# A change to a kernel

A Trainium2 kernel in Tile for eight cores. Each change is traced through the code before it is run; then its result is given, and at the end why.

## The inputs

From the reference program:

~~~python
D_MODEL = 1024
BATCH = 1
SEQ = 2048
DEPTH = 1
SSM_WIDTH = D_MODEL // 2
SSM_GROUP = 16
SSM_GROUPS = SSM_WIDTH // SSM_GROUP
SSM_STATE = 64
ATTN_HEADS = 8
ATTN_HEAD_DIM = 64
ATTN_WIDTH = ATTN_HEADS * ATTN_HEAD_DIM
Q_BLOCK = 128
LN_EPS = 1e-5
DEEPNORM_ALPHA = (2.0 * DEPTH) ** 0.25
DEEPNORM_BETA = (8.0 * DEPTH) ** -0.25
IN_SPLITS = (SSM_WIDTH, SSM_WIDTH, ATTN_WIDTH, ATTN_WIDTH, ATTN_WIDTH, ATTN_HEADS,
             ATTN_WIDTH, D_MODEL, D_MODEL)
IN_COLS = sum(IN_SPLITS)
kernel_name = "hybrid_s5_fox_gated_deepnorm"
~~~

The reference program's inputs, by name, type and shape, before any split over the cores:

~~~text
x: bfloat16 [1, 2048, 1024]
c: bfloat16 [1, 1024]
w_ada: bfloat16 [1, 1024, 3072]
b_ada: bfloat16 [1, 3072]
w_in: bfloat16 [1, 1024, 5128]
b_f: bfloat16 [1, 8]
lam_re: bfloat16 [1, 32, 64]
lam_im: bfloat16 [1, 32, 64]
log_dt: bfloat16 [1, 32]
ssm_b_re: bfloat16 [1, 32, 64, 16]
ssm_b_im: bfloat16 [1, 32, 64, 16]
ssm_c_re: bfloat16 [1, 32, 16, 64]
ssm_c_im: bfloat16 [1, 32, 16, 64]
ssm_d: bfloat16 [1, 512]
w_glu: bfloat16 [1, 512, 1024]
w_proj_ssm: bfloat16 [1, 512, 1024]
w_proj_attn: bfloat16 [1, 512, 1024]
w_out: bfloat16 [1, 1024, 1024]
ln_g: bfloat16 [1, 1024]
ln_b: bfloat16 [1, 1024]
~~~

## The kernel

This version passes the check below.

~~~python
import math
from contextlib import ExitStack
from concourse import bass, mybir
from concourse.masks import make_identity
F32 = mybir.dt.float32
BF = mybir.dt.bfloat16
ACT = mybir.ActivationFunctionType
OP = mybir.AluOpType
AX = mybir.AxisListType
S8 = ("core_a", "core_b", "hbm")
ALPHA = 2.0 ** 0.25
LN_EPS = 1e-5
MAGIC = 12582912.0
NEG = -1.0e30
GROUPS = [list(range(8))]
TWO_PI = 2 * math.pi * (1 - 2e-7)
def input_shard_spec():
    return {
        "w_ada": (None, None, S8),
        "b_ada": (None, S8),
        "lam_re": (None, S8, None),
        "lam_im": (None, S8, None),
        "log_dt": (None, S8),
        "ssm_b_re": (None, S8, None, None),
        "ssm_b_im": (None, S8, None, None),
        "ssm_c_re": (None, S8, None, None),
        "ssm_c_im": (None, S8, None, None),
        "ssm_d": (None, S8),
    }
def kernel(tc, ins, outs):
    nc = tc.nc
    st = ExitStack()
    with st:
        st.enter_context(nc.allow_non_contiguous_dma("small parameter loads"))
        st.enter_context(nc.allow_low_precision("bf16 compute"))
        st.enter_context(tc.manual_schedule())
        _body(tc, nc, ins, outs[0], st)
def _body(tc, nc, ins, out, st):
    V, A, G, T, SP = nc.vector, nc.scalar, nc.gpsimd, nc.tensor, nc.sync
    cst = st.enter_context(tc.sbuf_pool(name="cst", bufs=1))
    big = st.enter_context(tc.sbuf_pool(name="big", bufs=1))
    tmp = st.enter_context(tc.sbuf_pool(name="tmp", bufs=2))
    psm = st.enter_context(tc.psum_pool(name="psm", bufs=3))
    psx = st.enter_context(tc.psum_pool(name="psx", bufs=2))
    pss = st.enter_context(tc.psum_pool(name="pss", bufs=2))
    pso = st.enter_context(tc.psum_pool(name="pso", bufs=1))
    SZ = {F32: 4, BF: 2}
    cur = [0]
    place = {}
    def bt(name, shape, dt, at=None):
        n = SZ[dt]
        for d in shape[1:]:
            n *= d
        n = (n + 31) // 32 * 32
        if at is None:
            off = cur[0]
            cur[0] += n
        else:
            off = place[at[0]] + at[1]
        place[name] = off
        return big.tile(list(shape), dt, name=name, offset=off)
    def mm(shape=(128, 512), dt=F32):
        return psm.tile(list(shape), dt, name="mm", tag="mm")
    def ct(name, shape, dt=F32):
        return cst.tile(list(shape), dt, name=name)
    def sync_dep(later, earlier):
        tc.add_manual_dep(later.ins, earlier.ins.name,
                          mybir.DependencyInfo(mybir.DependencyClass.Sync, mybir.DependencyReason.DATA), reason="pace")
    modr = bt("modr", [16, 384], F32)
    qkr = bt("qkr", [128, 2, 8, 256], BF)
    vr = bt("vr", [128, 8, 132], BF)
    xdr = bt("xdr", [64, 8, 2, 256], BF)
    yr = bt("yr", [64, 8, 2, 256], BF)
    orv = [bt("orv0", [64, 8, 128], BF), bt("orv1", [64, 8, 128], BF)]
    x_sb = bt("x_sb", [128, 2, 1024], BF)
    wada = bt("wada", [128, 8, 384], BF)
    wqk = bt("wqk", [128, 8, 1024], BF)
    wxs0 = bt("wxs0", [128, 8, 512], BF)
    wvf = bt("wvf", [128, 8, 520], BF)
    wzs = bt("wzs", [128, 8, 512], BF)
    wza = bt("wza", [128, 8, 512], BF)
    wg = bt("wg", [128, 8, 2048], BF)
    zs = bt("zs", [128, 4, 256], BF)
    za = bt("za", [64, 8, 256], BF)
    gt = bt("gt", [128, 16, 256], BF)
    place["dead"] = cur[0]
    cur[0] += 8224
    qks = bt("qks", [64, 2, 8, 256], BF)
    shared = [modr[:], qkr[0:64], vr[:], xdr[:], yr[:], orv[0][:]]
    ccx = tc.collective(replica_groups=GROUPS, shared_outs=shared, sems=6)
    cc = ccx.__enter__()
    s_mod, s_qk, s_v, s_x, s_y, s_o = cc.sems
    cT = ct("cT", [128, 8], BF)
    SP.dma_start(out=cT[:], in_=ins["c"][0, :].rearrange("(p k) -> p k", k=8))
    wada_v = ins["w_ada"][0, :, :].rearrange("(p k) n -> p k n", k=8)
    A.dma_start(out=wada[:], in_=wada_v)
    onesb = ct("onesb", [128, 128], BF)
    V.memset(onesb[:], 1.0)
    warm = ct("warm", [1, 2])
    V.memset(warm[:], 0.0)
    A.activation(warm[:], warm[:], ACT.Tanh)
    lr = ct("lr", [128, 4], BF)
    li = ct("li", [128, 4], BF)
    ldt = ct("ldt", [128, 4], BF)
    G.dma_start(out=ldt[:], in_=ins["log_dt"][0, :].partition_broadcast(128))
    for h in range(2):
        G.dma_start(out=lr[h * 64:(h + 1) * 64, :], in_=ins["lam_re"][0, :, :].rearrange("g n -> n g"))
        G.dma_start(out=li[h * 64:(h + 1) * 64, :], in_=ins["lam_im"][0, :, :].rearrange("g n -> n g"))
    pid = nc.sync.partition_id()
    for b in range(2):
        SP.dma_start(out=x_sb[:, b, :], in_=ins["x"][0, bass.ds(pid * 128 + b * 1024, 128), :])
    bada = ct("bada", [1, 384], BF)
    SP.dma_start(out=bada[:], in_=ins["b_ada"][:, :])
    win = ins["w_in"][0].rearrange("(k p) n -> p k n", p=128)
    B1 = ct("B1", [128, 4, 16], BF)
    B2 = ct("B2", [128, 4, 16], BF)
    cnat = ct("cnat", [64, 2, 64], BF)
    d16 = ct("d16", [16, 4], BF)
    def param_loads():
        G.dma_start(out=B1[0:64], in_=ins["ssm_b_re"][0].rearrange("g n h -> n g h"))
        G.dma_start(out=B1[64:128], in_=ins["ssm_b_im"][0].rearrange("g n h -> n g h"))
        G.dma_start(out=B2[0:64], in_=ins["ssm_b_im"][0].rearrange("g n h -> n g h"))
        G.dma_start(out=B2[64:128], in_=ins["ssm_b_re"][0].rearrange("g n h -> n g h"))
        G.dma_start(out=cnat[:, 0, :], in_=ins["ssm_c_re"][0].rearrange("g h n -> (g h) n"))
        G.dma_start(out=cnat[:, 1, :], in_=ins["ssm_c_im"][0].rearrange("g h n -> (g h) n"))
        G.dma_start(out=d16[:], in_=ins["ssm_d"][0, :].rearrange("(g h) -> h g", g=4))
    def paced(o, i):
        d = SP.dma_start(out=o, in_=i)
        sync_dep(d, wl[-2])
        wl.append(d)
    identf = ct("identf", [128, 128])
    make_identity(nc, identf[:])
    ident = ct("ident", [128, 128], BF)
    G.tensor_copy(ident[:], identf[:])
    onesf = ct("onesf", [128, 128])
    V.memset(onesf[:], 1.0)
    sel8 = ct("sel8", [16, 8])
    G.affine_select(out=sel8[:], in_=onesf[0:16, 0:8], pattern=[[-2, 8]], compare_op=OP.is_ge, fill=0.0, base=0, channel_multiplier=1)
    G.affine_select(out=sel8[:], in_=sel8[:], pattern=[[2, 8]], compare_op=OP.is_ge, fill=0.0, base=1, channel_multiplier=-1)
    mhalf = ct("mhalf", [128, 2])
    V.memset(mhalf[:], -0.5)
    one0 = ct("one0", [1, 2], BF)
    V.memset(one0[:], 0.0)
    V.memset(one0[:, 0:1], 1.0)
    zb = ct("zb", [1, 272], BF)
    V.memset(zb[:], 0.0)
    qa = qkr[:, 0].rearrange("p r (b f) -> p b r f", b=2)
    ka = qkr[:, 1].rearrange("p r (b f) -> p b r f", b=2)
    kio = ct("kio", [128, 9])
    G.iota(kio[:], pattern=[[1, 9]], base=0, channel_multiplier=0, allow_small_or_imprecise_dtypes=True)
    cio = ct("cio", [128, 257])
    G.iota(cio[:], pattern=[[1, 257]], base=0, channel_multiplier=0, allow_small_or_imprecise_dtypes=True)
    V.memset(qkr[64:128], 0.0)
    def dummies(n):
        dmy = pso.tile([128, 260], F32, name="po", tag="po")
        for _ in range(n):
            T.matmul(dmy[:, 0:128], lhsT=onesb[:], rhs=onesb[:], start=True, stop=True)
    dummies(44)
    cf = ct("cf", [128, 8])
    A.activation(cf[:], cT[:], ACT.Tanh, scale=0.5)
    V.scalar_tensor_tensor(out=cf[:], in0=cf[:], scalar=1.0, in1=cT[:], op0=OP.add, op1=OP.mult)
    V.tensor_scalar(out=cf[:], in0=cf[:], scalar1=0.5, scalar2=None, op0=OP.mult)
    chl = ct("chl", [128, 8, 2], BF)
    V.tensor_copy(chl[:, :, 0], cf[:])
    V.tensor_tensor(out=chl[:, :, 1], in0=cf[:], in1=chl[:, :, 0], op=OP.subtract)
    tb = {}
    def frac(t, r):
        V.tensor_scalar(out=r, in0=t, scalar1=MAGIC, scalar2=MAGIC, op0=OP.add, op1=OP.subtract)
        V.tensor_tensor(out=t, in0=t, in1=r, op=OP.subtract)
    def tables():
        dt_ = ct("dt_", [128, 4])
        A.activation(dt_[:], ldt[:], ACT.Exp)
        a_ = ct("a_", [128, 4])
        V.tensor_tensor(out=a_[:], in0=lr[:], in1=dt_[:], op=OP.mult)
        tn = ct("tn", [128, 4])
        A.activation(tn[:], a_[:], ACT.Tanh, scale=0.5)
        f1 = ct("f1", [128, 4])
        rnd = ct("rnd", [128, 4, 9])
        ph = ct("ph", [128, 4, 9])
        V.scalar_tensor_tensor(out=f1[:], in0=li[:], scalar=1.0 / (2 * math.pi), in1=dt_[:], op0=OP.mult, op1=OP.mult)
        frac(f1[:], rnd[:, :, 0])
        V.tensor_tensor(out=ph[:], in0=f1[:].unsqueeze(2).to_broadcast([128, 4, 9]),
                        in1=kio[:].unsqueeze(1).to_broadcast([128, 4, 9]), op=OP.mult)
        frac(ph[:], rnd[:])
        yield
        em1 = ct("em1", [128, 4])
        V.tensor_scalar(out=em1[:], in0=tn[:], scalar1=-1.0, scalar2=1.0, op0=OP.mult, op1=OP.add)
        V.reciprocal(em1[:], em1[:])
        V.scalar_tensor_tensor(out=em1[:], in0=tn[:], scalar=2.0, in1=em1[:], op0=OP.mult, op1=OP.mult)
        cs = ct("cs", [128, 4, 9])
        V.tensor_scalar(out=cs[:], in0=ph[:], scalar1=0.25, scalar2=None, op0=OP.add)
        frac(cs[:], rnd[:])
        sinT = bt("sinT", [128, 4, 257], F32)
        cosT = bt("cosT", [128, 4, 257], F32)
        rT = bt("rT", [128, 4, 257], F32, at=("dead", 0))
        for g in range(4):
            V.tensor_scalar(out=sinT[:, g, :], in0=cio[:], scalar1=ph[:, g, 8:9], scalar2=None, op0=OP.mult)
        yield
        frac(sinT[:], rT[:])
        yield
        V.tensor_scalar(out=cosT[:], in0=sinT[:], scalar1=0.25, scalar2=None, op0=OP.add)
        frac(cosT[:], rT[:])
        yield
        shf = ct("shf", [128, 4])
        A.activation(shf[:], f1[:], ACT.Sin, scale=TWO_PI / 2)
        sn = ct("sn", [128, 4, 9])
        A.activation(sn[:], ph[:], ACT.Sin, scale=TWO_PI)
        A.activation(cs[:], cs[:], ACT.Sin, scale=TWO_PI)
        A.activation(sinT[:], sinT[:], ACT.Sin, scale=TWO_PI)
        A.activation(cosT[:], cosT[:], ACT.Sin, scale=TWO_PI)
        mg = ct("mg", [128, 4, 9])
        V.memset(mg[:, :, 0], 1.0)
        V.tensor_scalar(out=mg[:, :, 1], in0=em1[:], scalar1=1.0, scalar2=None, op0=OP.add)
        V.tensor_tensor(out=mg[:, :, 2], in0=mg[:, :, 1], in1=mg[:, :, 1], op=OP.mult)
        V.tensor_tensor(out=mg[:, :, 3:5], in0=mg[:, :, 1:3], in1=mg[:, :, 2:3].to_broadcast([128, 4, 2]), op=OP.mult)
        V.tensor_tensor(out=mg[:, :, 5:9], in0=mg[:, :, 1:5], in1=mg[:, :, 4:5].to_broadcast([128, 4, 4]), op=OP.mult)
        den = ct("den", [128, 4])
        t4 = ct("t4", [128, 4])
        V.tensor_tensor(out=den[:], in0=lr[:], in1=lr[:], op=OP.mult)
        V.tensor_tensor(out=t4[:], in0=li[:], in1=li[:], op=OP.mult)
        V.tensor_tensor(out=den[:], in0=den[:], in1=t4[:], op=OP.add)
        V.reciprocal(den[:], den[:])
        yield
        Pr = ct("Pr", [128, 4, 9])
        Pi = ct("Pi", [128, 4, 9])
        V.tensor_tensor(out=Pr[:], in0=mg[:], in1=cs[:], op=OP.mult)
        V.tensor_tensor(out=Pi[:], in0=mg[:], in1=sn[:], op=OP.mult)
        am1 = ct("am1", [128, 4])
        V.tensor_tensor(out=am1[:], in0=em1[:], in1=cs[:, :, 1], op=OP.mult)
        V.scalar_tensor_tensor(out=t4[:], in0=shf[:], scalar=-2.0, in1=shf[:], op0=OP.mult, op1=OP.mult)
        V.tensor_tensor(out=am1[:], in0=am1[:], in1=t4[:], op=OP.add)
        cr = ct("cr", [128, 4])
        ci = ct("ci", [128, 4])
        V.tensor_tensor(out=cr[:], in0=am1[:], in1=lr[:], op=OP.mult)
        V.tensor_tensor(out=t4[:], in0=Pi[:, :, 1], in1=li[:], op=OP.mult)
        V.tensor_tensor(out=cr[:], in0=cr[:], in1=t4[:], op=OP.add)
        V.tensor_tensor(out=cr[:], in0=cr[:], in1=den[:], op=OP.mult)
        V.tensor_tensor(out=ci[:], in0=Pi[:, :, 1], in1=lr[:], op=OP.mult)
        V.tensor_tensor(out=t4[:], in0=am1[:], in1=li[:], op=OP.mult)
        V.tensor_tensor(out=ci[:], in0=ci[:], in1=t4[:], op=OP.subtract)
        V.tensor_tensor(out=ci[:], in0=ci[:], in1=den[:], op=OP.mult)
        yield
        V.tensor_scalar(out=B2[0:64], in0=B2[0:64], scalar1=-1.0, scalar2=None, op0=OP.mult)
        X1 = ct("X1", [128, 4, 16])
        X2 = ct("X2", [128, 4, 16])
        X3 = ct("X3", [128, 4, 16])
        crb = cr[:].unsqueeze(2).to_broadcast([128, 4, 16])
        cib = ci[:].unsqueeze(2).to_broadcast([128, 4, 16])
        V.tensor_tensor(out=X1[:], in0=B1[:], in1=crb, op=OP.mult)
        V.tensor_tensor(out=X3[:], in0=B2[:], in1=cib, op=OP.mult)
        V.tensor_tensor(out=X1[:], in0=X1[:], in1=X3[:], op=OP.add)
        V.tensor_tensor(out=X2[:], in0=B2[:], in1=crb, op=OP.mult)
        V.tensor_tensor(out=X3[:], in0=B1[:], in1=cib, op=OP.mult)
        V.tensor_tensor(out=X2[:], in0=X2[:], in1=X3[:], op=OP.subtract)
        cn2 = ct("cn2", [64, 2, 128], BF)
        V.tensor_copy(cn2[:, 0, 0:64], cnat[:, 0, :])
        V.tensor_scalar(out=cn2[:, 0, 64:128], in0=cnat[:, 1, :], scalar1=-1.0, scalar2=None, op0=OP.mult)
        V.tensor_copy(cn2[:, 1, 0:64], cn2[:, 0, 64:128])
        V.tensor_scalar(out=cn2[:, 1, 64:128], in0=cnat[:, 0, :], scalar1=-1.0, scalar2=None, op0=OP.mult)
        yield
        def bk(t, lo, hi):
            return t[:, :, lo:hi].unsqueeze(3).to_broadcast([128, 4, hi - lo, 16])
        def bh(t):
            return t.unsqueeze(2).to_broadcast([128, 4, 8, 16])
        prd = bt("prd", [128, 4, 8, 16], F32, at=("wada", 0))
        prd2 = bt("prd2", [128, 4, 8, 16], F32, at=("wada", 2048))
        PrR = ct("PrR", [128, 4, 8])
        PiR = ct("PiR", [128, 4, 8])
        for s in range(8):
            G.tensor_copy(PrR[:, :, s], Pr[:, :, 7 - s])
            G.tensor_copy(PiR[:, :, s], Pi[:, :, 7 - s])
        WT = bt("WT", [128, 4, 15, 16], BF)
        V.memset(WT[:], 0.0)
        WTt = bt("WTt", [128, 4, 8, 16], BF)
        yield
        prdP = bt("prdP", [128, 4, 8, 16], F32, at=("dead", 4128))
        prdP2 = bt("prdP2", [128, 4, 8, 16], F32, at=("dead", 4128 + 2048))
        WTv = ((WT[:, :, 0:8, :], PrR, PiR, OP.add), (WTt[:], PiR, PrR, OP.subtract))
        for o, a, b2, op in WTv:
            V.tensor_tensor(out=prd[:], in0=bk(a, 0, 8), in1=bh(X1[:]), op=OP.mult)
            V.tensor_tensor(out=prd2[:], in0=bk(b2, 0, 8), in1=bh(X2[:]), op=OP.mult)
            V.tensor_tensor(out=o, in0=prd[:], in1=prd2[:], op=op)
            yield
        pc = psx.tile([128, 2, 64], BF, name="px", tag="px")
        for i in range(2):
            T.transpose(pc[:, i, :], cn2[:, i, :], ident[0:64, 0:64])
        dsel = ct("dsel", [16, 8, 16], BF)
        V.tensor_copy(dsel[:], ident[0:16, 0:16].unsqueeze(1).to_broadcast([16, 8, 16]))
        pd = psx.tile([128, 4], F32, name="px", tag="px")
        T.matmul(pd[:], lhsT=dsel[:].rearrange("p s h -> p (s h)"), rhs=d16[:], start=True, stop=True)
        C12 = ct("C12", [128, 2, 64], BF)
        V.tensor_copy(C12[:], pc[:])
        dsf = ct("dsf", [128, 4])
        V.tensor_copy(dsf[:], pd[:])
        tb.update(cosT=cosT, sinT=sinT, mg=mg, C12=C12, dsf=dsf)
        yield
        C1 = C12[:, 0, :].rearrange("p (g h) -> p g h", g=4)
        C2 = C12[:, 1, :].rearrange("p (g h) -> p g h", g=4)
        Gm = bt("Gm", [128, 4, 8, 16], BF)
        Gt = bt("Gt", [128, 4, 8, 16], BF)
        for o, x, y, op in ((Gm[:], C1, C2, OP.add), (Gt[:], C2, C1, OP.subtract)):
            G.tensor_tensor(out=prdP[:], in0=bk(Pr, 1, 9), in1=bh(x), op=OP.mult)
            G.tensor_tensor(out=prdP2[:], in0=bk(Pi, 1, 9), in1=bh(y), op=OP.mult)
            G.tensor_tensor(out=o, in0=prdP[:], in1=prdP2[:], op=op)
            yield
        tb.update(Gm=Gm, Gt=Gt, WT=WT, WTt=WTt)
    def tables2():
        WT, WTt, C12, dsf = tb["WT"], tb["WTt"], tb["C12"], tb["dsf"]
        WE = bt("WE", [128, 4, 2, 128], BF)
        MT = bt("MT", [128, 4, 128], BF)
        for g in range(4):
            pw = psx.tile([128, 2, 128], BF, name="px", tag="px")
            T.transpose(pw[:, 0, :], WT[:, g, 0:8, :].rearrange("p s h -> p (s h)"), ident[:])
            T.transpose(pw[:, 1, :], WTt[:, g].rearrange("p s h -> p (s h)"), ident[:])
            pl = psx.tile([128, 128], F32, name="px", tag="px")
            wflat = WT[:, g].rearrange("p s h -> p (s h)")
            for t in range(8):
                T.matmul(pl[:, t * 16:(t + 1) * 16], lhsT=wflat[:, (7 - t) * 16:(7 - t) * 16 + 128], rhs=C12[:, 0, g * 16:(g + 1) * 16],
                         start=True, stop=True)
            A.copy(WE[:, g], pw[:])
            V.scalar_tensor_tensor(out=MT[:, g, :], in0=identf[:], scalar=dsf[:, g:g + 1], in1=pl[:], op0=OP.mult, op1=OP.add)
            yield
        tb.update(WE=WE, MT=MT)
    tg1 = tables()
    def adv(g, n=1):
        for _ in range(n):
            next(g, None)
    adv(tg1, 1)
    pm = mm((2, 384))
    for k in range(8):
        T.matmul(pm[:], lhsT=chl[:, k, :], rhs=wada[:, k, :], start=(k == 0), stop=False)
    T.matmul(pm[:], lhsT=one0[:], rhs=bada[:], start=False, stop=True)
    dummies(110)
    mods = ct("mods", [2, 384])
    mcp = A.copy(mods[:], pm[:])
    wl = []
    for i in range(4):
        wl.append(SP.dma_start(out=wqk[:, 2 * i:2 * i + 2], in_=win[:, 2 * i:2 * i + 2, 1024:2048]))
        if i == 0:
            sync_dep(wl[0], mcp)
        if i >= 2:
            sync_dep(wl[i], wl[i - 2])
    bfb = ct("bfb", [128, 8], BF)
    SP.dma_start(out=bfb[:], in_=ins["b_f"][0, :].partition_broadcast(128))
    paced(wvf[:, 0:4], win[:, 0:4, 2048:2568])
    paced(wvf[:, 4:8], win[:, 4:8, 2048:2568])
    paced(wxs0[:, 0:4], win[:, 0:4, 0:512])
    paced(wxs0[:, 4:8], win[:, 4:8, 0:512])
    inc = cc.remote_dma_broadcast_einops(modr[:], mods[:], remote_sem=s_mod, repeat="R p f -> S (R p) f")
    cc.wait_inc(s_mod, inc, acquire=[modr[:]])
    zf = ct("zf", [128, 128])
    G.memset(zf[:], 0.0)
    mqk = ct("mqk", [128, 128], BF)
    G.affine_select(out=mqk[:], in_=zf[:], pattern=[[-1, 128]], compare_op=OP.is_ge, fill=NEG, base=0, channel_multiplier=1)
    mkq = ct("mkq", [128, 128], BF)
    G.affine_select(out=mkq[:], in_=zf[:], pattern=[[1, 128]], compare_op=OP.is_ge, fill=NEG, base=0, channel_multiplier=-1)
    triu = ct("triu", [128, 128])
    G.affine_select(out=triu[:], in_=onesf[:], pattern=[[1, 128]], compare_op=OP.is_ge, fill=0.0, base=0, channel_multiplier=-1)
    mv = ct("mv", [128, 2, 2])
    bst = ct("bst", [128, 2, 2, 6])
    for b in range(2):
        for c in range(2):
            V.bn_stats(bst[:, b, c, :], x_sb[:, b, c * 512:(c + 1) * 512])
        V.bn_aggr(mv[:, b, :], bst[:, b])
    rstd = ct("rstd", [128, 2])
    V.tensor_scalar(out=rstd[:], in0=mv[:, :, 1], scalar1=LN_EPS, scalar2=None, op0=OP.add)
    G.tensor_tensor(out=rstd[:], in0=rstd[:], in1=mhalf[:], op=OP.pow)
    param_loads()
    G.memset(qkr[64:65, 1], 1.0)
    nmr = ct("nmr", [128, 2])
    V.scalar_tensor_tensor(out=nmr[:], in0=mv[:, :, 0], scalar=-1.0, in1=rstd[:], op0=OP.mult, op1=OP.mult)
    nmhl = ct("nmhl", [128, 2, 2], BF)
    V.tensor_copy(nmhl[:, :, 0], nmr[:])
    V.tensor_tensor(out=nmhl[:, :, 1], in0=nmr[:], in1=nmhl[:, :, 0], op=OP.subtract)
    pnm = psx.tile([2, 256], F32, name="px", tag="px")
    for b in range(2):
        T.matmul(pnm[:, b * 128:(b + 1) * 128], lhsT=nmhl[:, b, :], rhs=ident[:], start=True, stop=True)
    nmrow = bt("nmrow", [2, 2, 256], BF, at=("qks", 1024))
    A.copy(nmrow[:], pnm[:].unsqueeze(1).to_broadcast([2, 2, 256]))
    dg = bt("dg", [128, 2, 2, 128], BF, at=("qks", 0))
    for b in range(2):
        V.tensor_scalar(out=dg[:, b, 0, :], in0=identf[:], scalar1=rstd[:, b:b + 1], scalar2=None, op0=OP.mult)
        V.scalar_tensor_tensor(out=dg[:, b, 1, :], in0=identf[:], scalar=rstd[:, b:b + 1], in1=dg[:, b, 0, :],
                               op0=OP.mult, op1=OP.subtract)
    pst = psx.tile([128, 512], F32, name="px", tag="px")
    pstv = pst[:, 0:24].rearrange("p (b r) -> p b r", b=3)
    for b in range(3):
        T.matmul(pstv[:, b, :], lhsT=modr[:, b * 128:(b + 1) * 128], rhs=sel8[:], start=True, stop=True)
    adv(tg1, 2)
    tl = ct("tl", [128, 24])
    shsc = ct("shsc", [128, 8])
    V.tensor_copy(tl[:].rearrange("p (r b) -> p b r", b=3), pstv)
    V.tensor_scalar(out=shsc[:], in0=tl[:, 8:16], scalar1=1.0, scalar2=None, op0=OP.add)
    ptr = [mm((128, 2, 256)) for _ in range(3)] + [psx.tile([128, 2, 256], F32, name="px", tag="px")]
    for kp in range(4):
        T.matmul(ptr[kp][:].rearrange("p i f -> p (i f)"), lhsT=onesb[0:2, :], rhs=nmrow[:].rearrange("p i f -> p (i f)"),
                 start=True, stop=False, skip_group_check=True)
    for kp in range(4):
        for i in range(2):
            k = kp * 2 + i
            for b in range(2):
                o = ptr[kp][:, i, b * 128:(b + 1) * 128]
                xb = x_sb[:, b, k * 128:(k + 1) * 128]
                last = i == 1 and b == 1
                T.matmul(o, lhsT=xb, rhs=dg[:, b, 0, :], start=False, stop=False, skip_group_check=True)
                T.matmul(o, lhsT=xb, rhs=dg[:, b, 1, :], start=False, stop=last, skip_group_check=True)
    eighth = bt("eighth", [16, 3, 128], F32, at=("wada", 4096))
    V.tensor_scalar(out=eighth[:], in0=sel8[:, 5:8].unsqueeze(2).to_broadcast([16, 3, 128]), scalar1=0.125, scalar2=None, op0=OP.mult)
    uT = bt("uT", [128, 8, 256], BF)
    u32 = bt("u32", [128, 8, 256], F32, at=("gt", 0))
    uL = bt("uL", [128, 8, 256], BF, at=("zs", 0))
    for dst in (uT, u32):
        for k in range(8):
            src = ptr[k // 2][:, k % 2, :]
            if (k // 2) % 2:
                V.tensor_scalar(out=dst[:, k, :], in0=src, scalar1=shsc[:, k:k + 1], scalar2=tl[:, k:k + 1], op0=OP.mult, op1=OP.add)
            else:
                A.activation(dst[:, k, :], src, ACT.Identity, scale=shsc[:, k:k + 1], bias=tl[:, k:k + 1])
    for kp in range(4):
        G.tensor_tensor(out=uL[:, 2 * kp:2 * kp + 2, :], in0=u32[:, 2 * kp:2 * kp + 2, :], in1=uT[:, 2 * kp:2 * kp + 2, :], op=OP.subtract)
    wxs = bt("wxs", [128, 8, 512], BF, at=("gt", 0))
    def wxs_perm(eng, k0, k1):
        for k in range(k0, k1):
            eng.tensor_copy(wxs[:, k, :].rearrange("p (j h g) -> p j g h", j=8, g=4),
                            wxs0[:, k, :].rearrange("p (j g h) -> p j g h", j=8, g=4))
    vs = bt("vs", [128, 8, 132], BF)
    G.memset(qkr[96:99, 0], 1.0)
    wxs_perm(V, 0, 8)
    adv(tg1, 7)
    for t in range(2):
        for hp in range(2):
            p = mm((128, 2, 256))
            for i in range(2):
                c0 = t * 512 + (hp * 2 + i) * 128
                for k in range(8):
                    T.matmul(p[:, i, :], lhsT=wqk[:, k, c0:c0 + 128], rhs=uT[:, k, :], start=(k == 0), stop=(k == 7))
            dst = qks[:, t, hp * 4:hp * 4 + 4, :].rearrange("p (a b) f -> p b a f", b=2)
            A.activation(dst[:, 0], p[0:64], ACT.Copy, scale=0.125 if t == 0 else 1.0)
            A.activation(dst[:, 1], p[64:128], ACT.Copy, scale=0.125 if t == 0 else 1.0)
    inc = cc.remote_dma_broadcast_einops(qkr[0:64], qks[:], remote_sem=s_qk, rearrange="R p t S f -> S p t R f")
    cc.wait_inc(s_qk, inc, acquire=[qkr[0:64]])
    paced(wzs[:, 0:4], win[:, 0:4, 512:1024])
    paced(wzs[:, 4:8], win[:, 4:8, 512:1024])
    fl = ct("fl", [128, 2, 8])
    for b in range(2):
        p = mm()
        pf = mm((128, 8))
        for k in range(8):
            T.matmul(p[:], lhsT=uT[:, k, b * 128:(b + 1) * 128], rhs=wvf[:, k, 0:512], start=(k == 0), stop=(k == 7))
            T.matmul(pf[:], lhsT=uT[:, k, b * 128:(b + 1) * 128], rhs=wvf[:, k, 512:520], start=(k == 0), stop=(k == 7))
        V.tensor_tensor(out=fl[:, b, :], in0=pf[:], in1=bfb[:], op=OP.add)
        A.copy(vs[:, :, b * 64:(b + 1) * 64], p[:].rearrange("p (h d) -> p h d", h=8))
    fa = ct("fa", [128, 2, 8])
    V.scalar_tensor_tensor(out=fa[:], in0=fl[:], scalar=-1.0, in1=fl[:], op0=OP.mult, op1=OP.max)
    A.activation(fa[:], fa[:], ACT.Exp, scale=-1.0)
    A.activation(fa[:], fa[:], ACT.Ln, bias=1.0)
    V.scalar_tensor_tensor(out=vs[:].bitcast(F32)[:, :, 64:66].rearrange("p h b -> p b h"), in0=fl[:], scalar=0.0, in1=fa[:],
                           op0=OP.min, op1=OP.subtract)
    inc = cc.remote_dma_broadcast_einops(vr[:], vs[:], remote_sem=s_v, rearrange="R p S f -> S p R f")
    cc.wait_inc(s_v, inc, acquire=[vr[:]])
    xs = bt("xs", [64, 4112], BF)
    xsv = xs[:, 0:4096].rearrange("p (r l f) -> p r l f", r=8, l=2)
    for jp in range(2):
        p = mm()
        for i in range(2):
            j = jp * 2 + i
            for k in range(8):
                T.matmul(p[:, i * 256:(i + 1) * 256], lhsT=wxs[:, k, j * 128:(j + 1) * 128], rhs=uT[:, k, :], start=(k == 0), stop=False)
                T.matmul(p[:, i * 256:(i + 1) * 256], lhsT=wxs[:, k, j * 128:(j + 1) * 128], rhs=uL[:, k, :], start=False, stop=(k == 7))
        x32 = bt("x32_%d" % jp, [128, 2, 256], F32, at=("dead", 2048 * jp))
        pv = p[:].rearrange("p (i c s) -> p i s c", i=2, s=8)
        A.copy(x32[:].rearrange("p i (s c) -> p i s c", s=8), pv)
        xo = xsv[:, 4 * jp:4 * jp + 4].rearrange("p (i h) l f -> p h i l f", h=2)
        for h in range(2):
            A.copy(xo[:, h, :, 0, :].rearrange("p i (s c) -> p i s c", s=8), pv[h * 64:h * 64 + 64])
        for h in range(2):
            V.tensor_tensor(out=xo[:, h, :, 1, :], in0=x32[h * 64:h * 64 + 64], in1=xo[:, h, :, 0, :], op=OP.subtract)
    inc = cc.remote_dma_broadcast_einops(xdr[:], xsv, remote_sem=s_x, rearrange="R p S l f -> S p R l f")
    cc.wait_inc(s_x, inc, acquire=[xdr[:]])
    paced(wza[:, 0:4], win[:, 0:4, 2568:3080])
    paced(wza[:, 4:8], win[:, 4:8, 2568:3080])
    for i in range(8):
        paced(wg[:, i:i + 1], win[:, i:i + 1, 3080:5128])
    wglu = bt("wglu", [128, 4, 1024], BF, at=("wxs0", 0))
    wgv = ins["w_glu"][0].rearrange("(r g h) n -> r h g n", g=4, h=16)
    for r in range(8):
        for hh in range(1):
            paced(wglu[(r % 2) * 64:(r % 2) * 64 + 64, r // 2, :], wgv[r])
    wps = bt("wps", [128, 4, 1024], BF, at=("wvf", 0))
    wpa = bt("wpa", [128, 4, 1024], BF, at=("wzs", 0))
    wo = bt("wo", [128, 8, 1024], BF, at=("wqk", 0))
    wpv = ins["w_proj_ssm"][0].rearrange("(k p) n -> p k n", p=128)
    wav = ins["w_proj_attn"][0].rearrange("(k p) n -> p k n", p=128)
    wov = ins["w_out"][0].rearrange("(k p) n -> p k n", p=128)
    for i in range(2):
        paced(wps[:, 2 * i:2 * i + 2], wpv[:, 2 * i:2 * i + 2])
    for i in range(4):
        paced(wo[:, 2 * i:2 * i + 2], wov[:, 2 * i:2 * i + 2])
    for i in range(2):
        paced(wpa[:, 2 * i:2 * i + 2], wav[:, 2 * i:2 * i + 2])
    lng = ct("lng", [128, 2, 1024], BF)
    paced(lng[:, 0, :], ins["ln_g"][0, :].partition_broadcast(128))
    paced(lng[:, 1, :], ins["ln_b"][0, :].partition_broadcast(128))
    def zgroup(w, j0, kind):
        p = mm((128, 2, 256))
        for i in range(2):
            for k in range(8):
                if kind == "g":
                    c0 = i * 1024 + j0 * 128
                else:
                    c0 = (j0 + i) * 128
                T.matmul(p[:, i, :], lhsT=w[:, k, c0:c0 + 128], rhs=uT[:, k, :], start=(k == 0), stop=(k == 7))
                if k == 3 or (k == 7 and i == 0):
                    yield
        if kind == "g":
            A.activation(gt[:, 2 * j0:2 * j0 + 2, :], p[:], ACT.Tanh, scale=0.5)
        else:
            th = tmp.tile([128, 2, 256], BF, name="th")
            A.activation(th[:], p[:], ACT.Tanh, scale=0.5)
            if kind == "s":
                V.scalar_tensor_tensor(out=zs[:, j0:j0 + 2, :], in0=th[:], scalar=1.0, in1=p[:], op0=OP.add, op1=OP.mult)
            else:
                for hh in range(2):
                    hs = slice(hh * 64, hh * 64 + 64)
                    V.scalar_tensor_tensor(out=za[:].rearrange("p (a b) f -> p b a f", b=2)[:, hh, j0:j0 + 2, :], in0=th[hs], scalar=1.0,
                                           in1=p[hs], op0=OP.add, op1=OP.mult)
        yield
    ss = {}
    def ssm_a():
        xl = bt("xl", [128, 4, 2, 256], BF, at=("wada", 0))
        xr2 = bt("xr2", [64, 8, 2, 256], BF, at=("xs", 0))
        for l in range(2):
            for b in range(2):
                eng = V if b else G
                eng.tensor_copy(xr2[:, :, l].rearrange("p s (b r c) -> p b r s c", b=2, r=8)[:, b],
                                xdr[:, :, l].rearrange("p r (s b c) -> p b r s c", s=8, b=2)[:, b])
        qs = [G, G]
        for s in range(8):
            qs[s % 2].dma_start(out=xl[s * 16:(s + 1) * 16].rearrange("h g l f -> h g (l f)"), in_=xr2[:, s].rearrange("p l f -> p (l f)"))
        ss["xl"] = xl
    def ssm_b():
        xl, WE, cosT, sinT, mg = ss["xl"], tb["WE"], tb["cosT"], tb["sinT"], tb["mg"]
        Ep = bt("Ep", [128, 4, 256], F32, at=("dead", 0))
        e2 = bt("e2", [128, 4, 256], F32, at=("dead", 4096))
        for gp in range(2):
            pe1 = psx.tile([128, 2, 256], F32, name="px", tag="px")
            pe2 = psx.tile([128, 2, 256], F32, name="px", tag="px")
            for i in range(2):
                g = gp * 2 + i
                T.matmul(pe1[:, i, :], lhsT=WE[:, g, 0, :], rhs=xl[:, g, 0, :], start=True, stop=True)
                T.matmul(pe2[:, i, :], lhsT=WE[:, g, 1, :], rhs=xl[:, g, 0, :], start=True, stop=True)
            gs = slice(gp * 2, gp * 2 + 2)
            V.tensor_tensor(out=Ep[:, gs, :], in0=pe1[:], in1=cosT[:, gs, 1:257], op=OP.mult)
            V.tensor_tensor(out=e2[:, gs, :], in0=pe2[:], in1=sinT[:, gs, 1:257], op=OP.mult)
            G.tensor_tensor(out=Ep[:, gs, :], in0=Ep[:, gs, :], in1=e2[:, gs, :], op=OP.add)
            yield
        H = bt("H", [128, 4, 257], F32, at=("xs", 0))
        G.memset(H[:, :, 0:1], 0.0)
        yield
        for g in range(4):
            V.tensor_tensor_scan(out=H[:, g, 1:257], data0=mg[:, g, 8:9].to_broadcast([128, 256]), data1=Ep[:, g, :], initial=0.0,
                                 op0=OP.mult, op1=OP.add)
            if g == 1:
                yield
        v1 = bt("v1", [128, 4, 256], BF, at=("dead", 0))
        v2 = bt("v2", [128, 4, 256], BF, at=("dead", 2048))
        G.tensor_tensor(out=v1[:], in0=H[:, :, 0:256], in1=cosT[:, :, 0:256], op=OP.mult)
        G.tensor_tensor(out=v2[:], in0=H[:, :, 0:256], in1=sinT[:, :, 0:256], op=OP.mult)
        ss.update(v1=v1, v2=v2)
        yield
    def ssm_c():
        xl, v1, v2, MT, Gm, Gt = ss["xl"], ss["v1"], ss["v2"], tb["MT"], tb["Gm"], tb["Gt"]
        yf = bt("yf", [128, 4, 256], F32, at=("dead", 4096))
        yl = bt("yl", [128, 4, 2, 256], BF, at=("qks", 0))
        ydr = bt("ydr", [64, 8, 2, 256], BF, at=("xs", 0))
        yq = bt("yq", [64, 8, 2, 256], BF, at=("xdr", 0))
        pys = []
        for gp in range(2):
            py = psx.tile([128, 2, 256], F32, name="px", tag="px")
            pys.append(py)
            for i in range(2):
                g = gp * 2 + i
                T.matmul(py[:, i, :], lhsT=MT[:, g, :], rhs=xl[:, g, 0, :], start=True, stop=False)
                T.matmul(py[:, i, :], lhsT=MT[:, g, :], rhs=xl[:, g, 1, :], start=False, stop=False)
                T.matmul(py[:, i, :], lhsT=Gm[:, g].rearrange("p t h -> p (t h)"), rhs=v1[:, g, :], start=False, stop=False)
                T.matmul(py[:, i, :], lhsT=Gt[:, g].rearrange("p t h -> p (t h)"), rhs=v2[:, g, :], start=False, stop=True)
        for gp in range(2):
            gs = slice(gp * 2, gp * 2 + 2)
            A.activation(yf[:, gs], pys[gp][:], ACT.Gelu_apprx_tanh)
        for gp in range(2):
            gs = slice(gp * 2, gp * 2 + 2)
            G.tensor_copy(yl[:, gs, 0], yf[:, gs])
            G.tensor_tensor(out=yl[:, gs, 1], in0=yf[:, gs], in1=yl[:, gs, 0], op=OP.subtract)
        qs = [G, G]
        for t in range(8):
            qs[t % 2].dma_start(out=ydr[:, t].rearrange("p l f -> p (l f)"), in_=yl[t * 16:(t + 1) * 16].rearrange("h g l f -> h g (l f)"))
        ss.update(ydr=ydr, yq=yq)
        yield
    def ssm_d():
        ydr, yq = ss["ydr"], ss["yq"]
        for l in range(2):
            for b in range(2):
                (V.tensor_copy if b else A.copy)(yq[:, :, l].rearrange("p r (b c t) -> p b r t c", b=2, t=8)[:, b],
                              ydr[:, :, l].rearrange("p t (b r c) -> p b r t c", b=2, r=8)[:, b])
        inc = cc.remote_dma_broadcast_einops(yr[:], yq[:], remote_sem=s_y, rearrange="R p S l f -> S p R l f")
        cc.wait_inc(s_y, inc, acquire=[yr[:]])
        yield
    tl_ = {}
    def gate_fold():
        gate = bt("gate", [128, 1024], F32, at=("wada", 0))
        pos = 0
        for r, c0 in ((0, 128), (1, 0), (2, 0)):
            p = psx.tile([128, 512], F32, name="px", tag="px")
            w = 384 - c0
            T.matmul(p[:, 0:w], lhsT=eighth[:, r, :], rhs=modr[:, c0:384], start=True, stop=True)
            A.copy(gate[:, pos:pos + w], p[:, 0:w])
            pos += w
        tl_["gate"] = gate
    def fold(k):
        G.tensor_tensor(out=wo[:, k, :], in0=wo[:, k, :], in1=tl_["gate"][:], op=OP.mult)
    def tail_ssm():
        yT = bt("yT", [128, 4, 2, 256], BF, at=("wza", 0))
        ys = bt("ys", [128, 4, 256], BF, at=("wza", 4096))
        yv = yr[:].rearrange("p (a b) l f -> p b a l f", b=2)
        for hh in range(2):
            V.tensor_copy(yT[hh * 64:hh * 64 + 64], yv[:, hh])
        yield
        for j in range(4):
            p = mm((128, 2, 256))
            for i in range(2):
                for l in range(i + 1):
                    for k in range(4):
                        T.matmul(p[:, i, :], lhsT=wglu[:, k, i * 512 + j * 128:i * 512 + (j + 1) * 128], rhs=yT[:, k, l, :],
                                 start=(k == 0 and l == 0), stop=(k == 3 and l == i))
                    yield
            tg = tmp.tile([128, 256], BF, name="tg")
            A.activation(tg[:], p[:, 1, :], ACT.Tanh, scale=0.5)
            gl = tmp.tile([128, 256], BF, name="gl")
            V.scalar_tensor_tensor(out=gl[:], in0=tg[:], scalar=1.0, in1=p[:, 0, :], op0=OP.add, op1=OP.mult)
            G.tensor_tensor(out=ys[:, j, :], in0=gl[:], in1=zs[:, j, :], op=OP.mult)
        yield
        ma = bt("ma", [128, 8, 256], BF, at=("xdr", 4096))
        for jp in range(4):
            p = mm((128, 2, 256))
            for i in range(2):
                j = jp * 2 + i
                for k in range(4):
                    T.matmul(p[:, i, :], lhsT=wps[:, k, j * 128:(j + 1) * 128], rhs=ys[:, k, :], start=(k == 0), stop=(k == 3))
                yield
            V.scalar_tensor_tensor(out=ma[:, 2 * jp:2 * jp + 2, :], in0=gt[:].rearrange("p (j i) f -> p i j f", i=2)[:, 0, 2 * jp:2 * jp + 2],
                                   scalar=1.0, in1=p[:], op0=OP.add, op1=OP.mult)
        tl_["ma"] = ma
        yield
    ah = ct("ah", [128, 2, 128], BF)
    V.tensor_scalar(out=ah[:, 0, :], in0=identf[:], scalar1=ALPHA, scalar2=None, op0=OP.mult)
    V.scalar_tensor_tensor(out=ah[:, 1, :], in0=identf[:], scalar=ALPHA, in1=ah[:, 0, :], op0=OP.mult, op1=OP.subtract)
    mv2 = ct("mv2", [128, 2, 2])
    bs2 = ct("bs2", [128, 2, 2, 6])
    rs2 = ct("rs2", [128, 2])
    def tail_attn(b):
        fin = bt("fin%d" % b, [128, 1024], BF, at=("dead", 2048 * b))
        og = bt("og%d" % b, [128, 4, 128], BF, at=("wza", 6144 + 1024 * b))
        bsl = slice(b * 128, (b + 1) * 128)
        for hh in range(2):
            V.tensor_tensor(out=og[hh * 64:hh * 64 + 64], in0=orv[b][:].rearrange("p (a b) f -> p b a f", b=2)[:, hh],
                            in1=za[:].rearrange("p (a b) f -> p b a f", b=2)[:, hh, :, bsl], op=OP.mult)
        yield
        mg_ = bt("mg_%d" % b, [128, 8, 128], BF, at=("xdr", 2048 * b))
        ma = tl_["ma"]
        for jq in range(2):
            p = mm((128, 4, 128))
            for i in range(4):
                j = jq * 4 + i
                for k in range(4):
                    T.matmul(p[:, i, :], lhsT=wpa[:, k, j * 128:(j + 1) * 128], rhs=og[:, k, :], start=(k == 0), stop=(k == 3))
                if i % 2:
                    yield
            js = slice(jq * 4, jq * 4 + 4)
            tq = tmp.tile([128, 4, 128], BF, name="tq")
            V.scalar_tensor_tensor(out=tq[:], in0=gt[:].rearrange("p (j i) f -> p i j f", i=2)[:, 1, js, bsl],
                                   scalar=1.0, in1=p[:], op0=OP.add, op1=OP.mult)
            V.tensor_tensor(out=mg_[:, js, :], in0=tq[:], in1=ma[:, js, bsl], op=OP.add)
        yield
        hp = []
        for hf in range(2):
            p = mm()
            hp.append(p)
            sl = slice(hf * 512, (hf + 1) * 512)
            for l in range(2):
                T.matmul(p[:], lhsT=ah[:, l, :], rhs=x_sb[:, b, sl], start=(l == 0), stop=False)
            for k in range(8):
                T.matmul(p[:], lhsT=mg_[:, k, :], rhs=wo[:, k, sl], start=False, stop=(k == 7))
                if k % 2:
                    yield
            V.bn_stats(bs2[:, b, hf, :], p[:])
        V.bn_aggr(mv2[:, b, :], bs2[:, b])
        V.tensor_scalar(out=rs2[:, b:b + 1], in0=mv2[:, b, 1:2], scalar1=LN_EPS, scalar2=None, op0=OP.add)
        G.tensor_tensor(out=rs2[:, b:b + 1], in0=rs2[:, b:b + 1], in1=mhalf[:, 0:1], op=OP.pow)
        yield
        for hf in range(2):
            sl = slice(hf * 512, (hf + 1) * 512)
            hn = bt("hn%d%d" % (b, hf), [128, 512], F32, at=("dead", 4096 + 2048 * hf))
            V.scalar_tensor_tensor(out=hn[:], in0=hp[hf][:], scalar=mv2[:, b, 0:1], in1=lng[:, 0, sl], op0=OP.subtract, op1=OP.mult)
            V.scalar_tensor_tensor(out=fin[:, sl], in0=hn[:], scalar=rs2[:, b:b + 1], in1=lng[:, 1, sl], op0=OP.mult, op1=OP.add)
        tl_["fin%d" % b] = fin
        yield
    z0 = zgroup(wzs, 0, "s")
    z1 = zgroup(wzs, 2, "s")
    lf = ct("lf", [128, 16])
    V.tensor_copy(lf[:].rearrange("p (b r) -> p r b", b=2), vr[:].bitcast(F32)[:, :, 64:66])
    adv(z0, 2)
    pcs = psx.tile([128, 32], F32, name="px", tag="px")
    T.matmul(pcs[:, 0:16], lhsT=triu[:], rhs=lf[:], start=True, stop=True)
    T.matmul(pcs[:, 16:32], lhsT=onesf[:], rhs=lf[:], start=True, stop=True)
    adv(z0, 2)
    tot = ct("tot", [128, 16])
    V.tensor_copy(tot[:], pcs[:, 16:32])
    pre = ct("pre", [128, 16])
    V.tensor_tensor_scan(out=pre[:], data0=onesf[:, 0:16], data1=tot[:], initial=0.0, op0=OP.mult, op1=OP.add)
    ncf = ct("ncf", [128, 16])
    V.tensor_tensor(out=ncf[:], in0=tot[:], in1=pre[:], op=OP.subtract)
    V.tensor_tensor(out=ncf[:], in0=ncf[:], in1=pcs[:, 0:16], op=OP.subtract)
    h3 = ct("h3", [128, 3, 16], BF)
    V.tensor_copy(h3[:, 0, :], ncf[:])
    V.tensor_tensor(out=ncf[:], in0=ncf[:], in1=h3[:, 0, :], op=OP.subtract)
    V.tensor_copy(h3[:, 1, :], ncf[:])
    V.tensor_tensor(out=ncf[:], in0=ncf[:], in1=h3[:, 1, :], op=OP.subtract)
    V.tensor_copy(h3[:, 2, :], ncf[:])
    adv(z1, 2)
    for q in range(4):
        pr_ = mm((3, 512))
        for b in range(4):
            T.matmul(pr_[:, b * 128:(b + 1) * 128], lhsT=h3[:, :, q * 4 + b], rhs=ident[:], start=True, stop=True)
        A.copy(ka[96:99, q // 2, (q % 2) * 4:(q % 2) * 4 + 4, :], pr_[:].rearrange("p (r f) -> p r f", r=4))
    vaug = bt("vaug", [128, 16, 65], BF, at=("vs", 0))
    G.memset(vaug[:, :, 64:65], 0.5)
    G.tensor_copy(vaug[:, :, 0:64].rearrange("p (b r) d -> p r b d", b=2), vr[:, :, 0:128].rearrange("p r (b d) -> p r b d", b=2))
    adv(z1, 3)
    adv(tg1, 30)
    ssm_a()
    def chain(*gs):
        for g in gs:
            yield from g
    def once(f, *a):
        f(*a)
        yield
    def lazy(f, *a):
        yield from f(*a)
    fill1 = chain(zgroup(wza, 0, "a"), tables2(), zgroup(wza, 2, "a"), zgroup(wg, 0, "g"),
                  lazy(ssm_b), zgroup(wg, 1, "g"), lazy(ssm_c), zgroup(wg, 2, "g"),
                  once(gate_fold), zgroup(wg, 3, "g"), lazy(ssm_d),
                  zgroup(wg, 4, "g"), once(fold, 0), zgroup(wg, 5, "g"), once(fold, 1), zgroup(wg, 6, "g"), once(fold, 2), zgroup(wg, 7, "g"),
                  once(fold, 3))
    KA = 99
    oT = bt("oT", [64, 16, 128], BF, at=("qks", 4096))
    def qblk(t, i):
        return t[0:KA, i // 8, i % 8, :]
    def max_units(q):
        mxp = tmp.tile([128, 4, 4], F32, name="mxp")
        V.memset(mxp[:], -3.0e38)
        for b in range(4):
            i = q * 4 + b
            nk = i + 1
            for kc in range((nk + 3) // 4):
                w = min(4, nk - kc * 4)
                ps = psx.tile([128, 512], F32, name="px", tag="px")
                diag = kc * 4 + w == nk
                kb = kc * 4
                T.matmul(ps[:, 0:w * 128], lhsT=qblk(qa, i), rhs=ka[0:KA, kb // 8, kb % 8:kb % 8 + w, :], start=True, stop=not diag)
                if diag:
                    T.matmul(ps[:, (w - 1) * 128:w * 128], lhsT=ident[:], rhs=mqk[:], start=False, stop=True)
                V.tensor_reduce(out=mxp[:, b, kc:kc + 1], in_=ps[:, 0:w * 128], axis=AX.X, op=OP.max)
                yield
        nm = tmp.tile([128, 4], BF, name="nm")
        V.tensor_reduce(out=nm[:], in_=mxp[:], axis=AX.X, op=OP.max, negate=True)
        yield
        pr_ = psx.tile([1, 512], F32, name="px", tag="px")
        for b in range(4):
            T.matmul(pr_[:, b * 128:(b + 1) * 128], lhsT=nm[:, b:b + 1], rhs=ident[:], start=True, stop=True)
        A.copy(qa[64:65, q // 2, (q % 2) * 4:(q % 2) * 4 + 4, :], pr_[:].rearrange("p (r f) -> p r f", r=4))
        yield
    def attn_chunk(q, mx, nmx, fl_, nfl, nfl2=None):
        po = pso.tile([128, 4, 65], F32, name="po", tag="po")
        T.matmul(po[:].rearrange("p a b -> p (a b)"), lhsT=zb[0:1, 0:128], rhs=zb[0:1, 0:260], start=True, stop=False, skip_group_check=True)
        nj = 4 * q + 4
        qv = qa[0:KA, q // 2, (q % 2) * 4:(q % 2) * 4 + 4, :]
        def av(j, pt, off):
            for b in range(off, 4):
                T.matmul(po[:, b, :], lhsT=pt[:, b * 128:(b + 1) * 128], rhs=vaug[:, j, :], start=False,
                         stop=(j == nj - 1), skip_group_check=True)
        prev = None
        for j in range(nj):
            off = max(0, j - 4 * q)
            ps = pss.tile([128, 512], F32, name="ps")
            dgl = j >= 4 * q
            T.matmul(ps[:, off * 128:512], lhsT=qblk(ka, j), rhs=qv[:, off:4, :], start=True, stop=not dgl)
            if dgl:
                T.matmul(ps[:, off * 128:off * 128 + 128], lhsT=ident[:], rhs=mkq[:], start=False, stop=True)
            pt = tmp.tile([128, 512], BF, name="pt")
            A.activation(pt[:, off * 128:512], ps[:, off * 128:512], ACT.Exp)
            if mx is not None:
                adv(mx, nmx)
            adv(fl_, nfl if j % 2 == 0 or nfl2 is None else nfl2)
            if prev is not None:
                av(*prev)
            prev = (j, pt, off)
        adv(fl_, 1)
        av(*prev)
        if mx is not None:
            adv(mx, 100)
        rc = tmp.tile([128, 4], F32, name="rc")
        V.reciprocal(rc[:], po[:, :, 64])
        on = tmp.tile([128, 4, 64], BF, name="on")
        V.tensor_tensor(out=on[:], in0=po[:, :, 0:64], in1=rc[:].unsqueeze(2).to_broadcast([128, 4, 64]), op=OP.mult)
        adv(fl_, 2)
        pt2 = psx.tile([64, 512], BF, name="px", tag="px")
        for b in range(4):
            T.transpose(pt2[:, b * 128:(b + 1) * 128], on[:, b, :], ident[:])
        V.tensor_copy(oT[:, 4 * q:4 * q + 4, :].rearrange("p r f -> p (r f)"), pt2[:])
    m0, m1, m2, m3 = (max_units(q) for q in range(4))
    adv(m0, 2)
    adv(fill1, 2)
    adv(m0, 2)
    adv(fill1, 2)
    adv(m0, 2)
    adv(m1, 2)
    attn_chunk(0, m1, 2, fill1, 2)
    attn_chunk(1, m2, 2, fill1, 2)
    inc = cc.remote_dma_broadcast_einops(orv[0][:], oT[:, 0:8, :], remote_sem=s_o, rearrange="R p S f -> S p R f")
    cc.wait_inc(s_o, inc, acquire=[orv[0][:]])
    attn_chunk(2, m3, 2, fill1, 2)
    adv(fill1, 100)
    ccx.__exit__(None, None, None)
    outr = [bt("outr%d" % b, [128, 8, 1024], BF, at=("wg", 16384 * b)) for b in range(2)]
    ccx = tc.collective(replica_groups=GROUPS, shared_outs=[outr[0][:], outr[1][:], orv[1][:]], sems=3)
    cc2 = ccx.__enter__()
    s_f0, s_o1, s_f1 = cc2.sems
    def send_fin(b, sem):
        inc = cc2.remote_dma_broadcast_einops(outr[b][:], tl_["fin%d" % b][:], remote_sem=sem, repeat="R p f -> S p R f")
        cc2.wait_inc(sem, inc, acquire=[outr[b][:]])
        ov = out[0, b * 1024:(b + 1) * 1024, :].rearrange("(r p) f -> p r f", p=128)
        for i in range(2):
            (SP if i else A).dma_start(out=ov[:, 4 * i:4 * i + 4], in_=outr[b][:, 4 * i:4 * i + 4])
    for k in range(4, 8):
        fold(k)
    fill2 = chain(tail_ssm(), lazy(tail_attn, 0))
    attn_chunk(3, None, 0, fill2, 2, 1)
    inc = cc2.remote_dma_broadcast_einops(orv[1][:], oT[:, 8:16, :], remote_sem=s_o1, rearrange="R p S f -> S p R f")
    cc2.wait_inc(s_o1, inc, acquire=[orv[1][:]])
    adv(fill2, 100)
    send_fin(0, s_f0)
    for _ in tail_attn(1):
        pass
    send_fin(1, s_f1)
    ccx.__exit__(None, None, None)
    print("SBUF", cur[0])
~~~

## The check

Each version is built for the chip and then run in the instruction-level simulator with its race detector on. The run must end, and the outputs must be finite and agree with the reference within bounds. A version can fail by a data race, a semaphore race, a deadlock, NaN or inf, wrong values, a read of memory that it has not written, or a refusal by the build. The simulator fills memory that was never written with NaN and refuses most reads of bytes that still belong to an earlier tile. Tile gives a tile its slot at its first write; tiles of one tag take their slots in the order in which the code first writes them, while other ready work may be reordered; a deadlock over slots is found when the kernel is built. The race detector takes semaphore waits and drains, with what follows from them, as order. Queue order serves between TensorE's matmuls and transposes, except in the row-tile case below; on another engine it does not order a compute instruction's write after an earlier compute instruction's read, whatever the distance. It also counts as data races, when nothing orders them, two engines on one PSUM bank and 32-partition quadrant, reads included; two matmuls from different row tiles of one tiling mode into one bank and quadrant; and two Pool instructions in which different Q7 cores both read or both write the same 16 partitions, the cores being counted from each operand's start partition. A wait on an engine's compute instruction covers its earlier compute instructions. Most reads of SBUF or PSUM bytes last written under another tensor's name are refused, padding included.

## Change 1, to the kernel above

~~~diff
--- before.py
+++ after.py
@@ -1,6 +1,8 @@
 import math
 from contextlib import ExitStack
 from concourse import bass, mybir
+from concourse.kernels.custom_comms.operand import DstId, get_peer_info, remote_transfer
+from concourse.libnrt import ArmIdentity
 from concourse.masks import make_identity
 F32 = mybir.dt.float32
 BF = mybir.dt.bfloat16
@@ -13,6 +15,7 @@
 MAGIC = 12582912.0
 NEG = -1.0e30
 GROUPS = [list(range(8))]
+ARMS = 128
 TWO_PI = 2 * math.pi * (1 - 2e-7)
 def input_shard_spec():
     return {
@@ -831,16 +834,33 @@
     attn_chunk(2, m3, 2, fill1, 2)
     adv(fill1, 100)
     ccx.__exit__(None, None, None)
-    outr = [bt("outr%d" % b, [128, 8, 1024], BF, at=("wg", 16384 * b)) for b in range(2)]
-    ccx = tc.collective(replica_groups=GROUPS, shared_outs=[outr[0][:], outr[1][:], orv[1][:]], sems=3)
+    wgf = wg[:].rearrange("p k n -> p (k n)")
+    outr = [wgf[:, b * 8192:(b + 1) * 8192].rearrange("p (r f) -> p r f", r=8) for b in range(2)]
+    ccx = tc.collective(replica_groups=GROUPS, shared_outs=[wg[:], orv[1][:]], sems=4)
     cc2 = ccx.__enter__()
-    s_f0, s_o1, s_f1 = cc2.sems
-    def send_fin(b, sem):
-        inc = cc2.remote_dma_broadcast_einops(outr[b][:], tl_["fin%d" % b][:], remote_sem=sem, repeat="R p f -> S p R f")
-        cc2.wait_inc(sem, inc, acquire=[outr[b][:]])
-        ov = out[0, b * 1024:(b + 1) * 1024, :].rearrange("(r p) f -> p r f", p=128)
-        for i in range(2):
-            (SP if i else A).dma_start(out=ov[:, 4 * i:4 * i + 4], in_=outr[b][:, 4 * i:4 * i + 4])
+    s_f0, s_o1, s_f1, s_f2 = cc2.sems
+    phys_of = {ArmIdentity(a, n=ARMS).logical: ArmIdentity(a, n=ARMS) for a in range(ARMS)}
+    def route(src, dst):
+        info = get_peer_info(src.pa, dst.pa)
+        return DstId(rid=info.peer_routing_id, pnc=info.peer_pid), info.peer_dma_mask
+    def send_fin(b, c0, c1, sem):
+        fin = tl_["fin%d" % b]
+        for arm in tc.SwitchCoreId([mybir.EngineType.Pool], n=ARMS):
+            rank = arm.logical % 8
+            base = arm.logical - rank
+            if rank:
+                to, mask = route(arm, phys_of[base])
+                cc2.remote_dma_fused([remote_transfer(dst_ids=[to], dma_engine_mask=mask, remote_sem=sem.sem,
+                                                      src=fin[:, c0:c1], dst=outr[b][:, rank, c0:c1])])
+            else:
+                total = sum(bin(route(phys_of[base + r], arm)[1]).count("1") for r in range(1, 8))
+                cc2.wait_inc(sem, total, acquire=[outr[b][:, 1:8, c0:c1]])
+    def store_own(b):
+        SP.dma_start(out=out[0, b * 1024:b * 1024 + 128, :], in_=tl_["fin%d" % b][:])
+    def store_rest(b, c0, c1):
+        ov = out[0, b * 1024:(b + 1) * 1024, c0:c1].rearrange("(r p) f -> p r f", p=128)
+        A.dma_start(out=ov[:, 1:4], in_=outr[b][:, 1:4, c0:c1])
+        SP.dma_start(out=ov[:, 4:8], in_=outr[b][:, 4:8, c0:c1])
     for k in range(4, 8):
         fold(k)
     fill2 = chain(tail_ssm(), lazy(tail_attn, 0))
@@ -848,9 +868,15 @@
     inc = cc2.remote_dma_broadcast_einops(orv[1][:], oT[:, 8:16, :], remote_sem=s_o1, rearrange="R p S f -> S p R f")
     cc2.wait_inc(s_o1, inc, acquire=[orv[1][:]])
     adv(fill2, 100)
-    send_fin(0, s_f0)
+    send_fin(0, 0, 1024, s_f0)
+    store_own(0)
+    store_rest(0, 0, 1024)
     for _ in tail_attn(1):
         pass
-    send_fin(1, s_f1)
+    send_fin(1, 0, 512, s_f1)
+    send_fin(1, 512, 1024, s_f2)
+    store_own(1)
+    store_rest(1, 0, 512)
+    store_rest(1, 512, 1024)
     ccx.__exit__(None, None, None)
     print("SBUF", cur[0])
~~~

### Trace

1. Hunks in order.
 - Imports: `DstId, get_peer_info, remote_transfer` and `ArmIdentity`.
 - Constant `ARMS = 128`.
 - `outr` stops being two fresh tiles at `("wg", 16384*b)` and becomes two views of tile `wg`. The second collective shares `[wg[:], orv[1][:]]` and takes four semaphores, adding `s_f2`.
 - `send_fin` changes from an all-to-all broadcast to a gather: ranks 1 to 7 send to rank 0 inside a Pool switch, and rank 0 waits. The stores move to `store_own` and `store_rest`.
 - The final calls: b=0 in one piece on `s_f0`, b=1 in two 512-column pieces on `s_f1` and `s_f2`.

2. View geometry. `wg` is [128, 8, 2048] BF, so 16384 elements per partition. `wgf[:, 0:8192]` as (r=8, f=1024) and `wgf[:, 8192:16384]` likewise cover bytes 0–16383 and 16384–32767, the same bytes as the old tiles. Rank 1, b=0 lands at elements 1024–2047; rank 7, b=1 at 8192+7168 = 15360 to 16383, the last element. Nothing runs past the row. Partition stays dim 0, as the Trainium skill requires for SBUF operands. SBUF does not grow.

3. Are the old weights still needed when a remote write lands? The readers of `wg` are the `zgroup(wg, 0..7, "g")` groups, all in `fill1`. `adv(fill1, 100)` follows `attn_chunk(2, m3, 2, fill1, 2)`, ahead of `ccx.__exit__` and of the second `tc.collective(... shared_outs=[wg[:], orv[1][:]] ...)`. The last chunk, `attn_chunk(3, None, 0, fill2, 2, 1)`, runs `fill2`, which reads `wglu`, `wps`, `wpa`, `wo`, none placed at `wg`. The whole `wg` is declared, so a sender's permission covers its slot, and rank 0's last matmul precedes the release.

4. Names. Who wrote the bytes that `store_rest` reads? On rank 0, slots 1–7 are written by peers through `outr[b][:, rank, c0:c1]`, which is the name `wg`. On ranks 1–7 no peer writes there, but `paced(wg[:, i:i + 1], ...)` for i = 0..7 filled every byte under `wg`. No `bt(..., at=("wg", ...))` remains, so no other name overwrote them. Neither NaN fill nor an earlier tile's bytes are read. Under separate `outr` tiles the idle ranks would have read bytes owned by another name; the view closes that.

5. One send by hand. At logical core 3: rank 3, base 0, `to` is the route to `phys_of[0]`, `src=fin[:, 0:1024]` is [128, 1024], and `dst=outr[0][:, 3, 0:1024]` is [128, 1024]. Shapes agree. At logical core 7, b=1, second piece: source columns 512–1023, destination elements 8192+7168+512 onward, 512 of them. At core 0, no send: the wait asks for the popcount of the seven masks, each computed by `route(phys_of[base + r], arm)` with the same argument order a sender uses. If each mask had 16 bits the total would be 112. Both sides derive the number from the same function. What one engine posts in this helper is not shown; the mask count is consistent with the Trainium skill's account that each participating DMA engine posts a +1 after its data.

6. Semaphore meeting. Could b=1's second half satisfy the first half's wait? The first waits on `s_f1` and the second on `s_f2`; b=0 has `s_f0`. Each semaphore has one batch of seven senders and one wait. This avoids the shared-count problem that the Trainium skill warns of for two DMAs in flight on one semaphore. Ranks 1–7 receive no increments on these three and have no wait on them. `s_o1` keeps its broadcast and wait.

7. Deadlock. Rank 0's first wait needs `send_fin(0)` from seven peers. Each peer reaches it after `adv(fill2, 100)`, which needs `orv[1]` no earlier than `tail_attn(1)`; the `s_o1` sends are issued by all ranks before it. Peers wait for nothing from rank 0 between that send and the next except the ready signal from collective entry. No cycle appears.

8. Source hazards. `fin0` is at dead+0..2047 and `fin1` at dead+2048..4095. During `tail_attn(1)` the writes near them go to `hn10` and `hn11` at dead+4096 and dead+6144, and to `fin1`. So the in-flight send and `store_own(0)` of `fin0` meet no later writer. `fin1` is complete when the `tail_attn(1)` loop ends, since its halves are vector writes that Tile tracks as dependencies of both pieces.

9. Receive hazards. `store_rest(0, 0, 1024)` reads elements 1024–8191 while b=1 peers write elements from 9216 on: disjoint. `store_rest(1, 0, 512)` reads columns 0–511 of each slot while the second piece writes 512–1023: disjoint. The acquire lists `outr[b][:, 1:8, c0:c1]`, exactly the union read by `1:4` and `4:8`. The wait sits in a switch arm, and Tile must order the ACT and SP stores after that block; the acquire access is what carries it. The b=1 send does not overwrite any slot of b=0.

10. DRAM rows. `store_own(b)` writes rows b*1024 to b*1024+127; `store_rest` covers r = 1..7, rows +128 to +1023, in disjoint column pieces. On rank 0 every row and column is written once, from `fin` of the right rank: rank r loaded x at `pid * 128 + b * 1024`.

11. Is `out` right on ranks 1–7? There `store_own` puts that rank's rows in rank 0's place and `store_rest` stores gate weights. These values are finite and wrong as a full output. Whether the check compares every core's copy or the group leader's is not in the printed lines. The code deliberately completes rank 0 alone and keeps idle ranks' reads legal, which fits an output taken from one core. Nothing printed refutes that.

12. Weighing. Routing, sums, names and overlaps close. The riskiest access is the ACT/SP read of peer-written `wg` slots, closed by `cc2.wait_inc(sem, total, acquire=[outr[b][:, 1:8, c0:c1]])`. The chief remaining risk is wrong values, should all eight copies be compared; behind it come the ordering across the switch arm and an unacquired part of `wg` at exit. The forecast is a pass with moderate confidence.

Verdict before the run: it passes the check (chance of passing: 66 in 100).

### Result

The version passed the check.

## Why change 1 passed

A near version read memory that it had not written, or went out of bounds:

~~~text
concourse.bass_interp.WorkerFailure: Worker process crashed during simulation: 2 (exit code 1), 4 (exit code 1), 5 (exit code 1)
Worker 2 raised RuntimeError: Attempt to read data for sbuf tensor outr0_1721 (id: 183) accessed memory that's potentially conflicting with
- wg_131 (line 64, id: 20)
(The other workers' errors are in this exception's `raised`, and on stderr.)
~~~

From that version to this one:

~~~diff
--- before.py
+++ after.py
@@ -835,6 +835,7 @@
     adv(fill1, 100)
     ccx.__exit__(None, None, None)
-    outr = [bt("outr%d" % b, [128, 8, 1024], BF, at=("wg", 16384 * b)) for b in range(2)]
-    ccx = tc.collective(replica_groups=GROUPS, shared_outs=[outr[0][:], outr[1][:], orv[1][:]], sems=4)
+    wgf = wg[:].rearrange("p k n -> p (k n)")
+    outr = [wgf[:, b * 8192:(b + 1) * 8192].rearrange("p (r f) -> p r f", r=8) for b in range(2)]
+    ccx = tc.collective(replica_groups=GROUPS, shared_outs=[wg[:], orv[1][:]], sems=4)
     cc2 = ccx.__enter__()
     s_f0, s_o1, s_f1, s_f2 = cc2.sems
@@ -854,5 +855,5 @@
             else:
                 total = sum(bin(route(phys_of[base + r], arm)[1]).count("1") for r in range(1, 8))
-                cc2.wait_inc(sem, total, acquire=[outr[b][:]])
+                cc2.wait_inc(sem, total, acquire=[outr[b][:, 1:8, c0:c1]])
     def store_own(b):
         SP.dma_start(out=out[0, b * 1024:b * 1024 + 128, :], in_=tl_["fin%d" % b][:])
~~~

The easiest place to break is ranks 1 to 7. `store_rest` runs on every core, but peers send only to rank 0 of `base`, so elsewhere nothing arrives in the gather buffer. By the settled rule on arms, a read after the join waits for the largest total, and the join pads the other arms up to it. The idle cores' stores therefore proceed, and must find bytes written under the name they read.

The near version placed fresh tiles there, `bt("outr%d" % b, ... at=("wg", 16384 * b))`. Its message names the pair: a read of `outr0_1721` on worker 2 met bytes of `wg_131`. The reader is a store in `store_rest`, the only printed reader of `outr[0]`.

This version reads `outr = [wgf[:, b * 8192:(b + 1) * 8192]...` of `wg`, filled by `paced(wg[:, i:i + 1], ...)` for i = 0..7. On idle cores the store reads the gate weights under their own name; on rank 0 the slots hold the peers' rows. The deciding rule comes from the check and the message: most reads of SBUF or PSUM bytes last written under another tensor's name are refused, this store's among them.

In the kernel before the change the broadcast wrote all of `outr` on every core, which protected the same placement. The acquire, `outr[b][:, 1:8, c0:c1]`, covers what `store_rest` reads.

On a chip. No chip run of this version is shown, and a pass in the simulator leaves that open.

The trace in hindsight. The forecast was right. Step 4 decided it and states the near version's failure almost exactly. Step 6 is false in saying that ranks 1–7 "have no wait on them": a read after the join waits for the largest total over the arms, and the join pads the others. Step 7 is false in "Peers wait for nothing from rank 0 between that send and the next except the ready signal": `tail_attn(1)` reads `orv[1]`, acquired on `s_o1`, whose 16 include 2 from rank 0; that send is issued earlier, so no cycle arises. Step 5 rested on an unshown count per mask, step 11 on an unshown comparison. The pass settles both for the simulator, with the order across the switch and the exit: idle cores' gate weights in `out` did not fail the check.

To carry over. When a broadcast becomes a gather to one core, check every core that still reads the receive buffer: if no peer writes there, the bytes must already be written under the name being read.
